# A change to a kernel

A Trainium2 kernel in raw Bass. Each change is traced through the code before it is run; then its result is given, and at the end why.

## The inputs

From the reference program:

~~~python
D_MODEL = 1024
BATCH = 1
SEQ = 1024
DEPTH = 2
DEC_BATCH = 8
DEC_SEQ = 16
PAST_LEN = 512
CHUNK = 64
N_ATTN_LAYERS = (DEPTH + 1) // 2
N_SSM_LAYERS = DEPTH // 2
EPS = 1e-6
F32 = jnp.float32
A_HEADS = 8
A_KV_HEADS = 2
A_GROUP = A_HEADS // A_KV_HEADS
HEAD_DIM = 64
A_WIDTH = A_HEADS * HEAD_DIM
KV_WIDTH = A_KV_HEADS * HEAD_DIM
WINDOW = 128
BAND_CHUNKS = WINDOW // CHUNK
ROPE_DIM = HEAD_DIM // 4
ROPE_THETA = 500000.0
ATTN_SCALE = HEAD_DIM ** -0.5
WIN_CACHE = min(WINDOW, PAST_LEN)
WIN_PROMPT = min(WINDOW, SEQ)
B_WIDTH = D_MODEL // 2
B_CONV = 3
AB_IN = A_WIDTH + 2 * KV_WIDTH + 3 * B_WIDTH
AB_OUT_IN = A_WIDTH + B_WIDTH
SSM_INNER = 2 * D_MODEL
SSM_HEADDIM = 64
SSM_HEADS = SSM_INNER // SSM_HEADDIM
SSM_GROUPS = 4
SSM_HPG = SSM_HEADS // SSM_GROUPS
SSM_STATE = 128
SSM_CONV = 4
SSM_GN = SSM_GROUPS * SSM_STATE
SSM_CONV_CH = SSM_INNER + 2 * SSM_GN
SSM_IN = 2 * SSM_INNER + 2 * SSM_GN + SSM_HEADS
D_FF = -(-8 * D_MODEL // (3 * 256)) * 256
def setup_inputs(seed: int = 0) -> dict:
    key = jax.random.key(seed)
    ks = jax.random.split(key, 26)
    NA, NS = N_ATTN_LAYERS, N_SSM_LAYERS
    def nrm(k, shape, scale):
        return jax.random.normal(k, shape, F32) * scale
    dt0 = jnp.exp(jax.random.uniform(ks[20], (NS, SSM_HEADS), F32, math.log(1e-3), math.log(1e-1)))
    return {
        'x_prompt': nrm(ks[0], (BATCH, SEQ, D_MODEL), 1.0),
        'x_sample': nrm(ks[1], (DEC_BATCH, DEC_SEQ, D_MODEL), 1.0),
        'cache_attn_k': nrm(ks[2], (NA, DEC_BATCH, WIN_CACHE, A_KV_HEADS, HEAD_DIM), 1.0),
        'cache_attn_v': nrm(ks[3], (NA, DEC_BATCH, WIN_CACHE, A_KV_HEADS, HEAD_DIM), 1.0),
        'state_sconv': nrm(ks[4], (NA, DEC_BATCH, B_CONV - 1, B_WIDTH), 1.0),
        'state_ssm_conv': nrm(ks[5], (NS, DEC_BATCH, SSM_CONV - 1, SSM_CONV_CH), 1.0),
        'state_ssm': nrm(ks[6], (NS, DEC_BATCH, SSM_HEADS, SSM_HEADDIM, SSM_STATE), 0.1),
        'norm_g': 1.0 + nrm(ks[7], (DEPTH, 4, D_MODEL), 0.05),
        'ab_w_in': nrm(ks[8], (NA, D_MODEL, AB_IN), D_MODEL ** -0.5),
        'ab_w_out': nrm(ks[9], (NA, AB_OUT_IN, D_MODEL), AB_OUT_IN ** -0.5),
        'attn_sinks': nrm(ks[10], (NA, A_HEADS), 0.5),
        'sconv_w': nrm(ks[11], (NA, B_CONV, B_WIDTH), B_CONV ** -0.5),
        'ssm_w_in': nrm(ks[12], (NS, D_MODEL, SSM_IN), D_MODEL ** -0.5),
        'ssm_conv_w': nrm(ks[13], (NS, SSM_CONV, SSM_CONV_CH), SSM_CONV ** -0.5),
        'ssm_conv_b': nrm(ks[14], (NS, SSM_CONV_CH), 0.02),
        'ssm_dt_bias': dt0 + jnp.log(-jnp.expm1(-dt0)),
        'ssm_a_log': jnp.log(jax.random.uniform(ks[15], (NS, SSM_HEADS), F32, 1.0, 16.0)),
        'ssm_d': 1.0 + nrm(ks[16], (NS, SSM_HEADS), 0.1),
        'ssm_norm_g': 1.0 + nrm(ks[17], (NS, SSM_INNER), 0.05),
        'ssm_w_out': nrm(ks[18], (NS, SSM_INNER, D_MODEL), SSM_INNER ** -0.5),
        'ffn_w_gate': nrm(ks[19], (DEPTH, D_MODEL, D_FF), D_MODEL ** -0.5),
        'ffn_w_up': nrm(ks[21], (DEPTH, D_MODEL, D_FF), D_MODEL ** -0.5),
        'ffn_w_down': nrm(ks[22], (DEPTH, D_FF, D_MODEL), D_FF ** -0.5),
    }
def setup_inputs(seed=0):
    import zlib
    import numpy as np
    out = dict(_drawn_inputs(seed))
    spreads = {}
    factors = {'attn_sinks': 8.0}
    for name, (base, spread) in spreads.items():
        noise = np.random.default_rng([zlib.crc32(name.encode()), seed]).standard_normal(out[name].shape)
        drawn = base * np.exp(spread * noise) if base else spread * noise
        out[name] = __import__('jax').numpy.asarray(drawn.astype(out[name].dtype))
    for name, factor in factors.items():
        out[name] = (out[name] * factor).astype(out[name].dtype)
    return out
~~~

## The kernel

This version passes the check below. Parts that the changes do not touch are left out, as marked.

~~~python
from contextlib import ExitStack
import numpy as np
import concourse.bass as bass
from concourse import mybir
F32, F16 = mybir.dt.float32, mybir.dt.float16
AF = mybir.ActivationFunctionType
ALU = mybir.AluOpType
AX_X = mybir.AxisListType.X
ds = bass.ds
P = 128
D, SEQ, STREAMS, STEP = 1024, 1024, 8, 16
T = SEQ + STREAMS * STEP
TT = T // P
BLOCKS, BW = 3, T // 3
BT = TT // BLOCKS
KD = D // P
# ... lines 17 to 169 left out
        self.early, self.tail = early, tail
# ... lines 171 to 396 left out
class Start:
    def __init__(self, c, ctx, tag, post, pre, x_in, x_out, y_banks, x_banks, bufs, early, pool_tiles, out=None):
        self.out = out
        self.c, self.post, self.pre, self.x_in, self.x_out = c, post, pre, x_in, x_out
        self.early, self.pool_tiles, self.x_banks = early, pool_tiles, x_banks
# ... lines 402 to 409 left out
        self.sq_ready, self.pair_ready, self.pair_used, self.root_ready = (
            c.sem(f"{tag}_{x}") for x in ("sq", "pair", "pair_used", "root"))
# ... lines 412 to 441 left out
    def sums(self, pe, b, i):
# ... lines 443 to 446 left out
        pe.matmul(self.x_banks[b][:, 0:BW], self.c.ones, self.sq[:, KD * b + 2 * i], start=(i == 0), stop=(i == KD // 2 - 1)
                  ).then_inc(self.pair_used, 1)
# ... lines 449 to 530 left out
    def root(self, act, b):
        c = self.c
        act.wait_ge(self.pair_used, KD // 2 * (self.squares.index(b) + 1))
# ... lines 534 to 577 left out
class Ahead:
    def __init__(self, c, ctx, tag, post, pre, x_in, x_out, y_banks, x_banks, xr, slots, h, made, pool_lo, pool_tiles=()):
# ... lines 580 to 588 left out
        self.sq_ready, self.pair_ready, self.pair_used, self.root_ready, self.factor_ready = (
            c.sem(f"{tag}_{x}") for x in ("sq", "pair", "pair_used", "root", "factor"))
# ... lines 591 to 617 left out
    def sums(self, pe, b):
        n = self.squares.index(b)
        for i in range(KD // 2):
            pe.wait_ge(self.pair_ready, KD // 2 * n + i + 1)
            pe.matmul(self.x_banks[b][:, 0:BW], self.c.ones, self.slot(b, 2 * i), start=(i == 0),
                      stop=(i == KD // 2 - 1)).then_inc(self.pair_used, 1)
# ... lines 624 to 644 left out
    def square(self, act, b, tiles):
        n = self.squares.index(b)
        for j in tiles:
            self.x_done(act, b, j + 1)
            if n >= 2:
                act.wait_ge(self.pair_used, KD // 2 * (n - 2) + j // 2 + 1)
            self.c.nc.scalar.activation(self.slot(b, j), self.c.y[:, j, blk(b)], AF.Square).then_inc(self.sq_ready, 1)
    def root(self, act, b):
        c = self.c
        act.wait_ge(self.pair_used, KD // 2 * (self.squares.index(b) + 1))
# ... lines 655 to 770 left out
def stage_qkv(c, block, a, s):
    nc, n, rot = c.nc, 6, 5
    with ExitStack() as ctx:
# ... lines 774 to 781 left out
        hi_ready, lo_ready, sq_ready, pair_ready, pair_used, root_ready, factor_ready, scaled = (
            c.sem("n0_" + x) for x in ("hi", "lo", "sq", "pair", "pair_used", "root", "factor", "tables"))
# ... lines 784 to 821 left out
        def _(pe):
# ... lines 823 to 828 left out
            def sums(b):
                def hook(k):
# ... lines 831 to 835 left out
                    pe.matmul(sum_bank[b % 2][:, 0:BW], c.ones, squares[:, KD * b + k - 1], start=(k == 1),
                              stop=(k == KD - 1)).then_inc(pair_used, 1)
# ... lines 838 to 854 left out
        def _(act):
# ... lines 856 to 863 left out
            def root(b):
                act.wait_ge(pair_used, KD // 2 * (b + 1))
# ... lines 866 to 1338 left out
def stage_project_y(c, block, tag, s, per, k_tiles, x_hi, x_lo, post, x_in, x_out, made=None, squares=True, mixed=None):
# ... lines 1340 to 1343 left out
    with ExitStack() as ctx:
# ... lines 1345 to 1347 left out
        early = Lead(c, ctx, tag + "_tail", post, None, x_in, x_out,
                     [c.psum(f"{tag}_tail{b}", [P, 512], ctx) for b in RES_EARLY],
                     lead_buffers(c, ctx, tag + "_tail", 1, 2, False), tail=True, squares=False)
        acc_ready, y_ready, sq_ready, sum_done = (c.sem(f"{tag}_{x}") for x in ("acc", "y", "sq", "sum"))
        if squares:
# ... lines 1353 to 1355 left out
            xsq_ready, pair_ready, pair_used, root_ready = (c.sem(f"{tag}_{x}") for x in ("xsq", "pair", "pair_used", "root"))
# ... lines 1357 to 1372 left out
        def _(pe):
            def last_step(i):
# ... lines 1375 to 1390 left out
                for k in range(KD // 2 if squares else 0):
                    pe.wait_ge(pair_ready, k + 1)
                    pe.matmul(x_bank[:, 0:BW], c.ones, x_sq[:, 2 * k], start=(k == 0), stop=(k == KD // 2 - 1)
                              ).then_inc(pair_used, 1)
# ... lines 1395 to 1417 left out
        def _(act):
            def last_step(i):
# ... lines 1420 to 1437 left out
                if squares:
                    act.wait_ge(pair_used, KD // 2)
# ... lines 1440 to 1517 left out
def stage_final(c, block, a, x_in, acc_ready, sum_done):
    with ExitStack() as ctx:
        banks = [c.psum(f"end_spread{b}", [P, 512], ctx) for b in range(BLOCKS)]
        lead = Lead(c, ctx, "end", (1, 3), None, x_in, a["y_out"], banks, lead_buffers(c, ctx, "end", 1, 4, False), early=True)
        @block.sync
        def _(sp):
            sp.wait_ge(acc_ready, 2 * BLOCKS * KD)
            lead.sync(sp)
            lead.sync_end(sp)
        @block.tensor
        def _(pe):
            pe.wait_ge(sum_done, BLOCKS * KD)
            lead.tensor(pe)
        @block.scalar
        def _(act):
            lead.scalar(act)
        @block.vector
        def _(dve):
            lead.vector(dve)
        @block.gpsimd
        def _(pool):
            lead.gpsimd(pool)
# ... lines 1540 to 1543 left out
def stage_gate_up(c, block, tag, s, mid_hi, mid_lo, post, pre, x_in, x_out, early, out=None):
    nc = c.nc
    with ExitStack() as ctx:
# ... lines 1547 to 1557 left out
        lead = Start(c, ctx, tag + "_lead", post, pre, x_in, x_out, bank[3:6], [bank[6], bank[7], bank[6]], (xr, sq), early,
# ... lines 1559 to 1591 left out
        def _(sp):
            lead.sync(sp)
# ... lines 1594 to 1614 left out
        def _(pe):
            def product(i, j, b, hook=None):
                hook = hook or lead.sums_late(pe, i, j, b)
# ... lines 1618 to 1624 left out
            lead.tensor(pe, first_step)
# ... lines 1626 to 1651 left out
            def body(m, is_first, is_last):
# ... lines 1653 to 1674 left out
                for p in range(2):
                    if is_first:
                        pe.wait_ge(lead.root_ready, BLOCKS)
# ... lines 1678 to 1698 left out
        def _(act):
            a = nc.scalar
            lead.scalar(act)
# ... lines 1702 to 1708 left out
            lead.root(act, 1 if early else 2)
            split_next(act, c.split_hi, 1, 0)
            for b in range(BLOCKS):
                if early and b == 2:
                    high(0, 0)
                    lead.root(act, 2)
# ... lines 1715 to 1730 left out
            act.wait_ge(lead.pair_used, BLOCKS * KD // 2)
            act.wait_ge(c.x_stored, 16 * c.x_stores)
            act.wait_ge(lead.lo_ready, BLOCKS * KD)
# ... lines 1734 to 1811 left out
        def _(dve):
            v = nc.vector
            lead.vector(dve)
            def scale(i, b):
                dve.wait_ge(acc_ready, acc_at(i, 0, b))
                dve.wait_ge(lead.factor_ready, b + 1)
# ... lines 1818 to 1828 left out
            lead.factor(dve, 1)
# ... lines 1830 to 1833 left out
            lead.factor(dve, 2)
# ... lines 1835 to 1837 left out
            def t_sums(k):
                low, up = (c.y[:, k, :], c.y[:, KD // 2 + k, :])
                g = c.gain(*pre, KD // 2 + k)
                if k == 0:
                    dve.wait_ge(lead.pair_used, BLOCKS * KD // 2)
# ... lines 1843 to 1950 left out
        def _(pool):
            g = nc.gpsimd
            lead.gpsimd(pool)
# ... lines 1954 to 1993 left out
def feed_forward(c, block, tag, s, layer, x_in, x_mid, x_out, early, out=None, squares=True):
# ... lines 1995 to 2068 left out
        v.tensor_scalar(self.w(4), self.w(3), -1.0, None, ALU.add).then_inc(self.step, 1)
        v.reciprocal(self.w(5), self.w(3)).then_inc(self.step, 1)
        dve.wait_ge(self.step, 5)
        v.tensor_tensor(self.w(4), self.w(2), self.w(4), ALU.subtract).then_inc(self.step, 1)
        dve.wait_ge(self.step, 6)
        v.tensor_tensor(self.w(4), self.w(4), self.w(5), ALU.mult).then_inc(self.step, 1)
        dve.wait_ge(self.step, 7)
        v.tensor_tensor(self.w(0), self.w(0), self.w(4), ALU.add).then_inc(self.step, 1)
        dve.wait_ge(self.step, 8)
        dve.wait_ge(self.ln_done, 1)
        v.tensor_tensor(self.flat(self.m.dt), self.w(0), self.w(1), ALU.add).then_inc(self.step, 1)
        v.tensor_scalar(self.neg_a[:, :], self.neg_a[:, :], -1.0, None, ALU.mult).then_inc(self.a_ready, 1)
        v.tensor_copy(self.m.d[:, :], self.rows[:, 2, :]).then_inc(self.step, 1)
        dve.wait_ge(self.step, 9)
        dve.wait_ge(self.a_ready, 1)
        v.tensor_tensor(self.dta[:, :, :], self.m.dt[:, :, :], self.neg_a[:, :].unsqueeze(1).to_broadcast([P, TT, SHEADS]),
                        ALU.mult).then_inc(self.da_ready, 1)
        dve.wait_ge(self.da_ready, 1)
        v.tensor_tensor(self.by_s[:, :, :], self.dta[:, TT - 1, :].unsqueeze(1).to_broadcast([P, STREAMS, SHEADS]),
                        c.stream_mask.unsqueeze(2).to_broadcast([P, STREAMS, SHEADS]), ALU.mult
                        ).then_inc(self.da_ready, 1)
        v.tensor_copy(self.m.tri_strict[:, :], c.tri_strict).then_inc(self.da_split, 1)
        v.tensor_copy(self.flat(self.m.da_hi), self.flat(self.dta)).then_inc(self.da_split, 1)
        dve.wait_ge(self.da_split, 2)
        v.tensor_tensor(self.flat(self.m.da_lo), self.flat(self.dta), self.flat(self.m.da_hi), ALU.subtract).then_inc(self.da_split, 1)
    def vector_end(self, dve):
        v, n = self.c.nc.vector, TT * SHEADS
        dve.wait_ge(self.sums_ready, 1)
        v.tensor_copy(self.w(2), self.ps_cum[:, 0:n]).then_inc(self.step, 1)
        dve.wait_ge(self.step, 11)
        v.tensor_tensor(self.w(3), self.ps_tot[:, 0:n], self.w(2), ALU.subtract).then_inc(self.diff_ready, 1)
    def scalar_start(self, act):
        nc, c = self.c.nc, self.c
        c.split_hi(act, self.s + 2, 0, self.acc_ready, 1)
        act.wait_ge(self.neg_abs, 1)
        nc.scalar.activation(self.w(2), self.w(1), AF.Exp).then_inc(self.exp_done, 1)
        nc.scalar.activation(self.neg_a[:, :], self.rows[:, 1, :], AF.Exp).then_inc(self.exp_done, 1)
        act.wait_ge(self.u_ready, 1)
        nc.scalar.activation(self.w(1), self.w(3), AF.Ln).then_inc(self.ln_done, 1)
    def scalar_end(self, act):
        nc, n, np_ = self.c.nc, TT * SHEADS, SEQ // P * SHEADS
        act.wait_ge(self.sums_ready, 1)
        nc.scalar.activation(self.flat(self.m.stream_decay), self.ps_str[:, 0:STREAMS * SHEADS], AF.Exp).then_inc(self.decays, 1)
        act.wait_ge(self.diff_ready, 1)
        nc.scalar.activation(self.flat(self.m.ea), self.ps_cum[:, 0:n], AF.Exp).then_inc(self.decays, 1)
        nc.scalar.activation(self.flat(self.m.chunk_decay), self.ps_tot[:, 0:np_], AF.Exp).then_inc(self.decays, 1)
        nc.scalar.activation(self.flat(self.m.dend), self.w(3), AF.Exp).then_inc(self.decays, 1)
        act.wait_ge(self.decays, 4)
def stage_ssm(c, a, s, m, x_in, x_out):
    nc = c.nc
    n_units, n_conv, n_z, n_out = 14, 6, 4, 4
    per_conv, per_out = BLOCKS * n_conv, 2 * BLOCKS * n_out
    with ExitStack() as ctx:
        sb = lambda name, shape, dt=F32: c.sbuf("ss_" + name, shape, dt, ctx)
        xbc = sb("xbc", [P, n_conv, T])
        pad = sb("pad", [P, 2, XW3])
        hist = sb("hist", [P, SG * n_conv, 1 + STREAMS, 3])
        taps = sb("taps", [P, 4, SG * n_conv])
        bias = sb("bias", [P, SG * n_conv])
        gains = sb("gains", [P, SG * 4])
        wz_hi, wz_lo = sb("wz_hi", [P, KD, GW], F16), sb("wz_lo", [P, KD, GW], F16)
        g_parts = sb("g_parts", [P, 2, 4, T], F16)
        g_hi, g_lo = g_parts[:, 0], g_parts[:, 1]
        x_tok, xdt, xdec = (sb(x, [P, 2, GW]) for x in ("x_tok", "xdt", "xdec"))
        seg_in, e = sb("seg_in", [P, 2, SHPG, P]), sb("e", [P, 2, SHPG, P])
        b_tok = sb("b_tok", [P, 2, P])
        decayed, junk = sb("decayed", [P, GW])[:, :], sb("junk", [P, GW], F16)[:, :]
        flat = pad[:, :, :].rearrange("p a b -> p (a b)")
        yt, zt, cbm = c.acc[:, 0:GW], c.acc[:, GW:2 * GW], c.acc[:, 2 * GW:2 * GW + P]
        sq = flat[:, 0:3 * BW].rearrange("p (b n) -> p b n", b=3)
        SLOTS = 4
        state = sb("state", [P, SLOTS, GW])
        ssq, root, inv = sb("ssq", [P, TT]), sb("root", [P, TT]), sb("inv", [P, TT])
        ps_yo, ps_yd, ps_st = (c.psum("ss_" + x, [P, 512], ctx) for x in ("yo", "yd", "st"))
        ps_x, ps_z, ps_bc = (c.psum("ss_" + x, [P, 512], ctx) for x in ("x", "zt", "bc"))
        ps_seg = [c.psum(f"ss_seg{k}", [P, 512], ctx) for k in range(2)]
        conv_bank = [ps_z, *ps_seg]
        out_bank = [ps_yo, ps_yd, ps_st]
        early = g_parts[:, :, :, :].rearrange("p a j t -> p (a j t)").bitcast(F32)
        xr, late = (xbc[:, k:k + 3, :].rearrange("p j t -> p (j t)") for k in (3, 0))
# ... lines 2149 to 2155 stand in the diff
        small_loaded, conv_acc, out_acc, y_zeroed = (sem(x) for x in ("small_loaded", "conv_acc", "out_acc", "y_zeroed"))
        pad_ready, hist_put, hist_kept, tap_done, xbc_ready = (
            sem(x) for x in ("pad", "hist_put", "hist_kept", "tap", "xbc"))
        xt_ready, x_copied, bc_ready, b_ready, cb_ready = (sem(x) for x in ("xt", "x_copied", "bcr", "b", "cb"))
        segin_ready, seg_ready, exp_ready, w_ready = (sem(x) for x in ("segin", "seg", "exp", "w"))
        xdt_ready, xd_ready, xdec_ready = (sem(x) for x in ("xdt_ready", "xd", "xdec"))
        z_ready, tanh_ready, zt_ready = (sem(x) for x in ("z_ready", "tanh", "zt_ready"))
        yo_ready, yo_used, yd_ready, yd_used, y_done, gated, sq_done = (
            sem(x) for x in ("yo_ready", "yo_used", "yd_ready", "yd_used", "y_done", "gated", "sq_done"))
        st_ready, dec_ready, h_ready = (sem(x) for x in ("st_ready", "dec", "h"))
        cm_zero, cm_ready, bm_ready = (sem(x) for x in ("cm_zero", "cm", "bm"))
        root_ready, inv_ready, yn_ready, t_ready, ghi_ready, glo_ready = (
            sem(x) for x in ("root_ready", "inv_ready", "yn", "t", "ghi", "glo"))
        y_ready, ysq_ready, ysum_done = (sem(x) for x in ("y", "ysq", "ysum"))
        state_loaded = [sem(f"state_loaded{r}") for r in range(SLOTS)]
        state_stored = [sem(f"state_stored{r}") for r in range(SLOTS)]
        hist_stored, waits_alone = sem("hist_stored"), sem("waits_alone")
        block = ctx.enter_context(nc.Block())
        def chunk(t):
            return slice(t * P, (t + 1) * P)
        def wait_ge(engine, semaphore, value):
            if not isinstance(value, int) or value > 0:
                engine.wait_ge(semaphore, value)
        def each_group(engine, body, end=None):
            body(0, True, False)
            with engine.Fori(1, SG - 1) as g:
                body(g, False, False)
            body(SG - 1, False, True)
            if end is not None:
                end()
        ORDER = (("conv", 0), ("conv", 1), ("out", 0), ("conv", 2), ("z", 0), ("z", 1), ("out", 1), ("conv", 3),
                 ("z", 2), ("z", 3), ("out", 2), ("conv", 4), ("conv", 5), ("out", 3))
        def unit(first, kind, n):
            if first:
                return n if kind == "conv" else n_conv + n
            return ORDER.index((kind, n))
        def turn_base(g):
            return s if isinstance(g, int) and g == 0 else s - n_out
        FIRST_SPLITS = ((2,), (3,), (4,), (5, 6), (7, 8), (9,))
        SPLITS = {("conv", 0): (2,), ("conv", 1): (3, 4), ("out", 0): (5, 6), ("conv", 2): (7, 8), ("out", 1): (9, 10),
                  ("conv", 3): (11,), ("out", 2): (12,), ("conv", 4): (13,), ("conv", 5): (14,), ("out", 3): (15,)}
        END = n_units
        def alone(engine):
            engine.sem_inc(waits_alone, 1)
        LAST = TT - 1
        PER_H = LAST + 1 + STREAMS
        PER_ST = LAST + STREAMS
        ring = [(k + 1) % SLOTS for k in range(STREAMS)]
        uses = [ring.count(r) for r in range(SLOTS)]
        turn = [ring[:k].count(ring[k]) for k in range(STREAMS)]
        def of_heads(v):
            return v.unsqueeze(2).to_broadcast([P, SHPG, SHD])
        def heads(t):
            return t.rearrange("p (h d) -> p h d", h=SHPG)
        def seg_part(t, part):
            both = seg_in[:, t % 2].rearrange("p h t -> p (h t)").bitcast(F16)
            return both[:, part * SHPG * P:(part + 1) * SHPG * P].rearrange("p (h t) -> p h t", h=SHPG)
        def head_cols(t, g):
            return t[:, ds(SHPG * g, SHPG)]
        @block.sync
        def _(sp):
            sp.dma_start(dt.rows, a["ssm_rows"]).then_inc(dt.rows_loaded, 16)
            lead.load_x(sp, BLOCKS - 1, xr)
            sp.dma_start(hist[:, :, :, :], a["ssm_hist"]).then_inc(small_loaded, 16)
            sp.dma_start(taps[:, :, :], a["ssm_taps"]).then_inc(small_loaded, 16)
            sp.dma_start(bias[:, :], a["ssm_bias"]).then_inc(small_loaded, 16)
            sp.dma_start(gains[:, :], a["ssm_gains"]).then_inc(small_loaded, 16)
            lead.store_x(sp)
            load_ring(c, sp, s - 1, s)
            def load_state(g, k):
                sp.dma_start(state[:, ring[k], :], a["state"][k, :, ds(g * GW, GW)]
                             ).then_inc(state_loaded[ring[k]], 16)
            def load_unit(g, j):
                u = turn_base(g) + 4 + j
                wait_ge(sp, c.w_hi_ready, u - 1 + n_units * g)
                wait_ge(sp, c.w_lo_ready, u - 1 + n_units * g)
                src = a["ssm_w"][ds(u - s + n_units * g, 1), :, :].rearrange("a p c -> (a p) c")
                sp.dma_start(c.w_raw[:, u % 2, 0:UNIT], src).then_inc(c.w_loaded[u % 2], 16)
            def group(g, first, last):
                for j in range(n_units - (n_out if first else 0)):
# ... lines 2236 to 2263 left out
            lead.sync_end(sp)
            sp.wait_ge(hist_stored, 16)
        @block.tensor
        def _(pe):
# ... lines 2268 to 2383 left out
            def group(g, first, last):
                if first:
                    c.weights_split(pe, s - 1)
                    weights(0, g)
                    lead.tensor(pe, project_first, lambda b: dt.project(pe, b))
# ... lines 2389 to 2430 left out
        def _(act):
# ... lines 2432 to 2503 left out
            def group(g, first, last):
                if first:
                    lead.scalar(act)
# ... lines 2507 to 2564 left out
        def _(dve):
            v_ = nc.vector
            lead.vector(dve)
# ... lines 2568 to 2666 left out
                                                  gains[:, ds(4 * g + j, 1)], g_hi[:, j, chunk(t)],
                                                  ALU.mult, ALU.subtract)
                ins.then_inc(glo_ready, 1)
            def add_block(g, q, n, b, bank=out_bank):
                wait_ge(dve, out_acc, 6 * q + 3 * n + b + 1 + per_out * g)
                y = c.y[:, 2 * q + n, blk(b)]
                v_.scalar_tensor_tensor(y, bank[b][:, 0:BW], 1 / WSCALE, y, ALU.mult, ALU.add).then_inc(y_ready, 1)
            def add_square(n):
                b = n % 3
                dve.wait_ge(ysq_ready, n + 1)
                if n < 3:
                    ins = v_.tensor_copy(c.acc[:, blk(b)], sq[:, b, :])
                else:
                    dve.wait_ge(ysum_done, n - 2)
                    ins = v_.tensor_tensor(c.acc[:, blk(b)], c.acc[:, blk(b)], sq[:, b, :], ALU.add)
                ins.then_inc(ysum_done, 1)
            def group(g, first, last):
                if not first:
                    normed(g - 1, LAST)
                for j in range(n_conv):
                    wait_ge(dve, conv_acc, 3 * (j + 1) + per_conv * g)
                    if first:
                        for k in FIRST_SPLITS[j]:
                            split(g, k, k - n_conv if k >= n_conv else None)
                        convolve(g, j)
                        if j == 1:
                            dt.vector_end(dve)
                        continue
                    q = (None, 0, 1, 2, None, 3)[j]
                    if q is None:
                        splits(g, "conv", j)
                    convolve(g, j, q)
                    if j == 0:
                        result_lo(g - 1, LAST)
                    if q is not None:
                        splits(g, "out", q)
                if first:
                    split(g, n_units - n_out)
                    split(g, n_units - n_out + 1)
                    wait_ge(dve, y_zeroed, 1)
                    dve.wait_ge(dt.decays, 4)
                for r in range(SLOTS):
                    wait_ge(dve, state_stored[r], 16 * (uses[r] + (r == 0)) * g)
                v_.memset(state[:, 0, :], 0.0).then_inc(h_ready, 1)
                for i in range(TT):
                    if i:
                        silu_z(g, i - 1)
                    if i >= 3:
                        result_lo(g, i - 3)
                    weigh(g, i)
                    if i:
                        outputs(g, i - 1)
                    if i >= 2:
                        normed(g, i - 2)
                    decayed_inputs(g, i)
                result_lo(g, LAST - 2)
                for k in range(STREAMS):
                    next_state(g, LAST, k)
                    if k == 0:
                        normed(g, LAST - 1)
                    if k == 1:
                        silu_z(g, LAST)
                    if k == 3:
                        result_lo(g, LAST - 1)
                outputs(g, LAST)
            def end():
                g = SG - 1
                normed(g, LAST)
                result_lo(g, LAST)
                for q in range(n_out):
                    for n in range(2):
                        for b in range(BLOCKS):
                            add_block(g, q, n, b, conv_bank)
                            y_n = 6 * q + 3 * n + b
                            if y_n:
                                add_square(y_n - 1)
                    c.split_lo(dve, turn_base(g) + n_units * g + END + q + 2, 0, out_acc, 6 * (q + 1) + per_out * g)
                add_square(per_out - 1)
            each_group(dve, group, end)
        @block.gpsimd
# ... lines 2747 to 2752 stand in the diff
                return (hist[:, ds(row, 1), 0, :].rearrange("p a t -> p (a t)"),
                        hist[:, ds(row, 1), 1:1 + STREAMS, :].rearrange("p a s t -> p (a s) t"))
            def put_history(g, j):
                _, streams = sequences(pad[:, j % 2, :], 3)
                old, olds = rows_of(g, j)
                if j < 2:
                    wait_ge(pool, tap_done, 8 * n_conv * g)
                else:
                    wait_ge(pool, tap_done, 8 * (j - 1) + 8 * n_conv * g)
                p_.tensor_copy(pad[:, j % 2, 0:3], old)
                p_.tensor_copy(streams(0, 3), olds).then_inc(hist_put, 1)
            def keep_history(g, j):
                _, streams = sequences(pad[:, j % 2, :], 3)
                old, olds = rows_of(g, j)
                wait_ge(pool, pad_ready, 4 * (j + 1) + 4 * n_conv * g)
                wait_ge(pool, hist_put, j + 1 + n_conv * g)
                alone(pool)
                p_.tensor_copy(old, pad[:, j % 2, SEQ:SEQ + 3])
                p_.tensor_copy(olds, streams(STEP, 3)).then_inc(hist_kept, 1)
            def seg_input(g, t):
                v, p = TT * g + t, t % 2
                if t == 1:
                    wait_ge(pool, yo_ready, TT * g)
                else:
                    wait_ge(pool, seg_ready, v - 1 if t else v)
                for part, da in enumerate((m.da_hi, m.da_lo)):
                    ins = p_.tensor_tensor(seg_part(t, part), c.tri_incl.unsqueeze(1).to_broadcast([P, SHPG, P]),
                                           head_cols(da[:, t, :], g).unsqueeze(2).to_broadcast([P, SHPG, P]),
                                           ALU.mult)
                ins.then_inc(segin_ready, 1)
            def inputs(g, t):
                v, p = TT * g + t, t % 2
                wait_ge(pool, x_copied, v + 1)
                wait_ge(pool, yd_ready, v - 1 if t >= 2 else TT * g)
                wait_ge(pool, xdec_ready, v - 1 if t >= 2 else TT * g)
                p_.tensor_tensor(heads(xdt[:, p, :]), heads(x_tok[:, p, :]), of_heads(head_cols(m.dt[:, t, :], g)),
                                 ALU.mult).then_inc(xdt_ready, 1)
                if t < LAST:
                    wait_ge(pool, h_ready, t + 1 + PER_H * g)
                    p_.tensor_tensor(heads(decayed), heads(state[:, 0, :]),
                                     of_heads(head_cols(m.chunk_decay[:, t, :], g)), ALU.mult).then_inc(dec_ready, 1)
                wait_ge(pool, xdt_ready, v + 1)
                alone(pool)
                p_.tensor_tensor(heads(x_tok[:, p, :]), heads(x_tok[:, p, :]), of_heads(head_cols(m.d, g)),
                                 ALU.mult).then_inc(xd_ready, 1)
            def streams_inputs(g):
                q = 1 - LAST % 2
                wait_ge(pool, seg_ready, TT - 1 + TT * g)
                alone(pool)
                p_.memset(seg_in[:, q], 0.0).then_inc(cm_zero, 1)
                wait_ge(pool, cm_zero, 1 + g)
                alone(pool)
                for k in range(STREAMS):
                    p_.tensor_copy(seg_in[:, q, k, k * STEP:(k + 1) * STEP],
                                   xbc[:, 5, SEQ + k * STEP:SEQ + (k + 1) * STEP]).then_inc(cm_ready, 1)
                wait_ge(pool, yd_ready, TT - 1 + TT * g)
                wait_ge(pool, b_ready, TT + TT * g)
                p_.tensor_tensor(e[:, q], b_tok[:, LAST % 2, :].unsqueeze(1).to_broadcast([P, STREAMS, P]),
                                 c.stream_mask.unsqueeze(2).to_broadcast([P, STREAMS, P]), ALU.mult
                                 ).then_inc(bm_ready, 1)
            def stream_decays(g):
                for k in range(STREAMS):
                    r = ring[k]
                    wait_ge(pool, state_loaded[r], 16 * (turn[k] + 1) + 16 * uses[r] * g)
                    wait_ge(pool, h_ready, LAST + 1 + k + PER_H * g)
                    p_.tensor_tensor(heads(decayed), heads(state[:, r, :]),
                                     of_heads(head_cols(m.stream_decay[:, k, :], g)), ALU.mult
                                     ).then_inc(dec_ready, 1)
            def group(g, first, last):
                for j in range(n_conv):
                    put_history(g, j)
                    if j in (2, 3) and not first:
                        wait_ge(pool, out_acc, 6 * (j - 1) + per_out * (g - 1))
                        seg_input(g, j - 2)
                    keep_history(g, j)
                    if j == 2 and first:
                        lead.sync_end(pool)
                        p_.memset(c.y[:, :, :], 0.0).then_inc(y_zeroed, 1)
                if first:
                    pool.wait_ge(dt.da_split, 3)
# ... lines 2833 to 2915 left out
def _group_order(w):
    x, b, c = np.split(w, [SG * GW, SG * GW + SG * SN], axis=-1)
    lead = w.shape[:-1]
    parts = [y.reshape(lead + (SG, -1)) for y in (x, b, c)]
# ... lines 2920 to 3001 left out
~~~

## The check

Each version is built for the chip and then run in the instruction-level simulator with its race detector on. The run must end, and the outputs must be finite and agree with the reference within bounds. A version can fail by a data race, a semaphore race, a deadlock, NaN or inf, wrong values, a read of memory that it has not written, or a refusal by the build. The simulator fills memory that was never written with NaN and refuses most reads of bytes that still belong to an earlier tile.

## Change 1, to the kernel above

~~~diff
--- before.py
+++ after.py
@@ -2149,7 +2149,7 @@
         xr = xr[:, 0:KD * BW].rearrange("p (j t) -> p j t", j=KD)
         slots = [x[:, k * BW:(k + 1) * BW] for x, n in ((late, 9), (early, 4), (flat, 3)) for k in range(n)]
         lead = Ahead(c, ctx, "dt_lead", (0, 3), (1, 0), x_in, x_out, conv_bank, [None, ps_yd, ps_st], xr, slots,
-                     early[:, 4 * BW:(4 + KD) * BW].rearrange("p (j t) -> p j t", j=KD), (0,), 4, (5, 7))
+                     early[:, 4 * BW:(4 + KD) * BW].rearrange("p (j t) -> p j t", j=KD), (0,), 0, ())
         dt = Dt(c, s - 1, m, [ps_yo, ps_yd, ps_st, ps_x], *(
             x[:, :, :, :].rearrange("p a h t -> p (a h t)") for x in (seg_in, e)))
         sem = lambda name: c.sem("ss_" + name)
@@ -2747,6 +2747,7 @@
         def _(pool):
             p_ = nc.gpsimd
             lead.gpsimd(pool)
+            pool.wait_ge(lead.pair_used, 2 * KD // 2)
             pool.wait_ge(small_loaded, 64)
             def rows_of(g, j):
                 row = n_conv * g + j
~~~

### Trace

1. Hunk 1 changes the last two arguments of `Ahead(c, ctx, "dt_lead", ...)`: `pool_lo` goes from 4 to 0 and `pool_tiles` from `(5, 7)` to `()`. It touches the work shares of the lead and its buffers: `xr` and `slots` over `xbc`, `g_parts` and `pad`, plus `h` over `g_parts`. Hunk 2 adds `pool.wait_ge(lead.pair_used, 2 * KD // 2)` after `lead.gpsimd(pool)` and before the `small_loaded` wait. No tile, bank or semaphore is allocated.

2. Signature: `made, pool_lo, pool_tiles=()`. The call binds `made=(0,)`, `pool_lo=0`, `pool_tiles=()`. The empty tuple is the declared default. Zero for `pool_lo` leaves GpSimd no low-part share. The bodies that divide the shares (591 to 617, 624 to 644, 655 to 770) are left out, so whether the Vector engine picks up the rest, and how each count is formed, cannot be read here.

3. Value of the new wait. `2 * KD // 2` with `KD = 8` is 8. `sums(pe, b)` runs `range(KD // 2)`, four matmuls, each `.then_inc(self.pair_used, 1)`. `x_banks` is `[None, ps_yd, ps_st]` and `made` is `(0,)`, so block 0 has no sum bank and two blocks are summed. Values run 1 to 4 for the first block and 5 to 8 for the second. The value 8 is reachable and is the last one. `root` waits for `4 * (index + 1)`, that is 4 and 8, which agrees.

4. Does GpSimd need that wait? `slots` takes 9 pieces of `late`, 4 of `early`, 3 of `flat`, in all 16, for two blocks of 8 squares. If the slots are filled in list order, the three in `flat`, at elements 0 to 1151, serve j = 5, 6, 7 of the second block. `flat` is `pad`. The first GpSimd writes there after the lead are `put_history(0, 0)`: `p_.tensor_copy(pad[:, j % 2, 0:3], old)` lands on elements 0 to 2 of the first flat slot, and the stream gaps land beyond element 1024, all but the last in the third. Its `wait_ge(pool, tap_done, 0)` is skipped by the wrapper for values not above 0.

5. Is `pad` then free? The writers are ScalarE squares, the pair addition follows, and the PE reads after `pe.wait_ge(self.pair_ready, 4 * n + i + 1)`. The semaphore is attached to the matmul, and the Trainium skill's PSUM page says an update on an engine instruction fires at its completion. At `pair_used` 8 all eight reads have ended, and so have the additions behind `pair_ready`. This closes the use of `pad` that the removed GpSimd share might have ordered before.

6. Could the wait deadlock? The eighth sum needs pairs of squares of the lead, built from `x_in` and `y`. What GpSimd does later is history, `seg_input`, `inputs`, `streams_inputs`, `stream_decays`, and the clearing of `c.y`. `hist_put` serves convolution, which the Vector engine starts after `lead.vector(dve)` and after `conv_acc` reaches 3, covering three blocks. The PE's lead runs in `lead.tensor(pe, project_first, ...)`, ahead of conv work after the lead. No printed line makes a sum depend on GpSimd beyond `lead.gpsimd`, which precedes the wait.

7. Semaphore race on the wait: `pair_used` is incremented only by PE matmuls, which the Trainium skill says complete in program order. A single producer and the full count leave no alternative set of increments.

8. Other GpSimd writes that used to follow its low-part work. `p_.memset(c.y[:, :, :], 0.0)` comes after `keep_history(g, 2)`, which waits `pad_ready` 12, and after `put_history(g, 2)`, which waits `tap_done` 8. The first taps are Vector work following `lead.vector`, so Vector reads of `c.y` in the lead lie behind it; `lead.sync_end(pool)` also precedes it. `seg_in` and `e`, lent to `Dt`, are written only after `pool.wait_ge(dt.da_split, 3)` in the first group. That `keep_history` itself waits `hist_put` before reading keeps the core-to-core warning satisfied.

9. Could the moved low parts overrun `h` or `xr`? `early` spans `2 * 4 * 1152 / 2 = 4608` fp32; `h` ends at `12 * 384 = 4608`. The region is unchanged. `g_parts` and `xbc` get new contents only from later work on other engines, whose lines in the lead are left out.

10. Weighing: the riskiest new access is GpSimd's early history copy into `pad`, and `pair_used` at 8 closes it. What remains open is only the unseen handling of an empty share in `Ahead`. The forecast is that the version passes.

Verdict before the run: it passes the check (chance of passing: 76 in 100).

### Result

The version passed the check. It also gave the right result on a Trainium2 chip.

## Why change 1 passed

A near version failed with a data race:

~~~text
RaceCondition: Single-core race (core 0)
WRITE(ss_pad) without proper synchronization with prior op READ(ss_pad) which is Pool instruction #213, but this WRITE is only synchronized with Pool instructions through #210.
Prior Instruction I-16905 :  PL TensorTensor wait:S[dt_lead_sq]>=14 out=[dt.float32@ss_g_parts_set+1152:[[4608, 128], [1, 384]]] in=[dt.float32@ss_g_parts_set+1152:[[4608, 128], [1, 384]], dt.float32@ss_pad_set:[[2358, 128], [1, 384]]] op=AluOpType.add  update:S[dt_lead_pair]++1
Current Instruction I-16909 :  PL TensorCopy wait:S[ss_small_loaded]>=64 out=[dt.float32@ss_pad_set:[[2358, 128], [1, 3]]] in=[dt.float32@ss_hist_set:[[648, 128], [1, 3]]] 
~~~

From that version to this one:

~~~diff
--- before.py
+++ after.py
@@ -2748,4 +2748,5 @@
             p_ = nc.gpsimd
             lead.gpsimd(pool)
+            pool.wait_ge(lead.pair_used, 2 * KD // 2)
             pool.wait_ge(small_loaded, 64)
             def rows_of(g, j):
~~~

The riskiest place is Pool's first history copy, `p_.tensor_copy(pad[:, j % 2, 0:3], old)`. For group 0 and `j = 0` its `tap_done` wait has value 0 and is skipped.

In the near version this copy is I-16909. It writes elements 0 to 2 of `ss_pad`, while I-16905, a Pool add, reads elements 0 to 383 there. The message says the copy is synchronized only through Pool instruction #210, and the read is #213. So the message's rule is that Pool program order alone does not order the pair.

The added `pool.wait_ge(lead.pair_used, 2 * KD // 2)` supplies the order. I-16905 waits for 14 squares and adds slots 12 and 13, the third pair of the second block. The code makes PE wait for `pair_ready` 7 before using that sum and 8 before the last. At `pair_used` 8 every pair addition has completed.

The older kernel has the same copy without this wait. Likely its GpSimd share of the lead waited on something later than the sums; those lines are left out.

The Trainium skill warns of stale reads across different Pool cores. Both operands here start at partition 0 and cover 128, so each core meets only its own partitions. The near version was not run on a chip as far as is shown.

The trace in hindsight. Step 5 decided it: reads of `pad` finish before `pair_used` reaches 8, including "the additions behind `pair_ready`". It did not name Pool as the adding engine, which is the pair in the message.

Step 9 is false: "only from later work on other engines". I-16905 is a Pool instruction and writes `ss_g_parts` at element 1152 in place.

Step 4's guess of list-order filling is borne out: 9 + 3 = 12 puts slot 12 at element 1152 of `early`, and slot 13 is the first of `flat`. The pass settles step 2's doubt about the empty share and step 6's doubt about deadlock in the simulator; the chip result was also right. Steps 2, 6 and 9 rested partly on left-out lines.

To carry over. When an engine's share of work is removed, check whether its remaining GpSimd reads of a lent buffer are still followed by a semaphore wait that covers their completion before GpSimd overwrites that buffer.
